# A change to a kernel

A Trainium2 kernel in raw Bass. Each change is traced through the code before it is run; then its result is given, and at the end why.

## The inputs

From the reference program:

~~~python
D_MODEL = 2048
BATCH = 1
SEQ = 256
DEPTH = 1
CTX_LEN = 256
GRID_W = 64
HEAD_DIM = 128
DA_HEADS = 8
DA_HALF = HEAD_DIM // 2
MLA_HEADS = 8
MLA_NOPE = 128
MLA_ROPE = 64
MLA_V = 128
Q_RANK = 384
KV_RANK = 256
ROPE_DIM = 64
ROPE_BASE = 10000.0
D_FF = 5632
CONV_W = 3
N_MOD = 6
EPS = 1e-6
Q_BLOCK = 128
DA_WIDTH = DA_HEADS * HEAD_DIM
MLA_WIDTH = MLA_HEADS * MLA_V
MIX_WIDTH = DA_WIDTH + MLA_WIDTH
MLA_QK = MLA_NOPE + MLA_ROPE
IN_WIDTH = 3 * DA_WIDTH + Q_RANK + KV_RANK + MLA_ROPE
DA_SCALE = 1.0 / math.sqrt(DA_HALF)
MLA_SCALE = 1.0 / math.sqrt(MLA_QK)
DEPTH_2 = 2
DN_QK_HEADS = 8
DN_V_HEADS = 16
DN_DK = 128
DN_DV = 128
DN_CONV = 4
DN_CHUNK = 64
SW_HEADS = 8
SW_PATTERNS = ((128, 1), (512, 4), (2048, 16))
SW_GROUPS = 3
SW_BLOCK = 128
ROPE_THETA = 500000.0
ROPE_DIM_2 = HEAD_DIM // 4
SC_WIDTH = 3072
SC_CONV = 3
A_Q = DN_QK_HEADS * DN_DK
A_K = DN_QK_HEADS * DN_DK
A_V = DN_V_HEADS * DN_DV
A_Z = A_V
B_Q = SW_GROUPS * SW_HEADS * HEAD_DIM
B_Z = B_V
def setup_inputs(seed=0):
    out = dict(first_inputs(seed))
    for name, value in second_inputs(seed + 1).items():
        if name != "x":
            out[name + "_2"] = value
    return out
def setup_inputs(seed=0):
    import zlib
    import numpy as np
    out = dict(_drawn_inputs(seed))
    spreads = {}
    factors = {'norm1_w': 4.827,
     'q_norm_w': 8.0,
     'kv_norm_w': 8.0,
     'lambda_q1': 4.41,
     'lambda_q2': 64.0,
     'lambda_k2': 3.883,
     'subln_w': 3.724,
     'conv_b': 8.0,
     'norm2_w': 4.902}
    for name, (base, spread) in spreads.items():
        noise = np.random.default_rng([zlib.crc32(name.encode()), seed]).standard_normal(out[name].shape)
        drawn = base * np.exp(spread * noise) if base else spread * noise
        out[name] = __import__('jax').numpy.asarray(drawn.astype(out[name].dtype))
    for name, factor in factors.items():
        out[name] = (out[name] * factor).astype(out[name].dtype)
    return out
~~~

## The kernel

This version passes the check below. Parts that the changes do not touch are left out, as marked.

~~~python
import math
from contextlib import ExitStack
import numpy as np
import concourse.bass as bass
from concourse import mybir
F32 = mybir.dt.float32
F32R = mybir.dt.float32r
ALU = mybir.AluOpType
ACT = mybir.ActivationFunctionType
AX = mybir.AxisListType.X
P = 128
SEQ = 256
TILES = SEQ // P
D = 2048
KT = D // P
CHUNK = 512
CT = CHUNK // P
GROUP = 4
RING = 4
EPS = 1e-6
HEADS = 8
HD = 128
HALF = HD // 2
DA_W = HEADS * HD
NOPE, ROPE, VD = 128, 64, 128
Q_RANK, KV_RANK = 384, 256
OFF_K, OFF_V, OFF_CQ = DA_W, 2 * DA_W, 3 * DA_W
OFF_CKV = OFF_CQ + Q_RANK
OFF_KR = OFF_CKV + KV_RANK
IN_W = OFF_KR + ROPE
# ... lines 31 to 61 left out
N_PROJ = 40
def k_groups(n_k, n_groups):
    cuts = [n_k * g // n_groups for g in range(n_groups + 1)]
    out = [(a, b - a) for a, b in zip(cuts, cuts[1:])]
    assert all(0 < n <= GROUP for _, n in out)
    return out
class Count:
    def __init__(self, engine, sem):
        self.engine, self.sem, self.n, self.loop_at = engine, sem, 0, None
# ... lines 71 to 73 left out
        i, first, per_turn, start = self.loop_at
# ... lines 75 to 77 left out
    def done(self, instruction):
        self.n += 1
        instruction.then_inc(self.sem, 1)
        if self.loop_at is None:
# ... lines 82 to 92 left out
def at(v, i, step):
    return v if i is None else v + i * step
def build_program(nc, A, out):
    with ExitStack() as ctx:
        sems = {}
        def sem(name):
            if name not in sems:
                sems[name] = ctx.enter_context(nc.semaphore(name))
            return sems[name]
# ... lines 102 to 104 left out
        def place(name, shape, dt=F32, at=None):
            size = (int(np.prod(shape[1:])) * 4 + 31) // 32 * 32
            off = top[0] if at is None else at
            if at is None:
# ... lines 109 to 119 left out
        raw = [place(f"raw{s}", [P, GROUP, CHUNK]) for s in range(RING)]
        w_hi = [place(f"w_hi{s}", [P, GROUP, CHUNK], F32R) for s in range(RING)]
        w_lo = [place(f"w_lo{s}", [P, GROUP, CHUNK], F32R) for s in range(RING)]
        A0 = top[0]
        a_hi = place("a_hi", [P, KT, SEQ], F32R)
        a_lo = place("a_lo", [P, KT, SEQ], F32R)
# ... lines 126 to 140 left out
        condf = place("condf", [P, KT, 2])
# ... lines 142 to 150 left out
        m1 = col[:, pos:pos + 2 * KT].rearrange("p (k j) -> p k j", j=2)
        sh1 = col[:, pos + 2 * KT:pos + 4 * KT].rearrange("p (k j) -> p k j", j=2)
        pos += 4 * KT
# ... lines 154 to 161 left out
        pieces, accs = N_PROJ, 0
        def layer(name, w, chunks, n_k, n_groups, k0=0, both=False):
            nonlocal pieces, accs
            layers[name] = Layer(w, chunks, k_groups(n_k, n_groups), pieces, accs, k0, both)
            pieces, accs = layers[name].p1, layers[name].c1
        layer("wo", A["w_o"][0], 4, KT, 4)
        layer("up0", A["w_up"][0], 12, KT, 4)
        layer("down0", A["w_down"][0], 4, 24, 8, k0=0)
        layer("up1", A["w_up"][0], 10, KT, 4)
        layer("down1", A["w_down"][0], 4, 20, 8, k0=24)
        hyb = A["hyb_w_in_2"][0]
        for name, chunks in HYBRID:
            layer(name, hyb, chunks, KT, 4)
        layer("hout", A["hyb_w_out_2"][0], 4, 24, 8)
        layer("scin", A["sc_w_in_2"][0], 4 * SC_W // CHUNK, KT, 4)
        layer("scout", A["sc_w_out_2"][0], 4, SC_KT, 8)
        def dram(name, shape):
            return nc.dram_tensor(name, shape, F32, kind="Internal").ap()
        MOD = dram("mod_rows", (2, ADA_COLS, CHUNK))
        PROJ = dram("proj", (2 * SEQ, IN_W))
        PQ = dram("proj_q", (SEQ, HEADS * (NOPE + ROPE)))
        PKV = dram("proj_kv", (2 * SEQ, HEADS * (NOPE + VD)))
# ... lines 184 to 192 left out
        def load_piece(sp, L, p, kt, n_k, c_at, ncols=CHUNK, i=None, step=0):
            s = p % RING
            if p >= N_PROJ + RING or i is not None:
                sp.wait_ge(sem("lo_done"), at(p - RING + 1, i, step))
            k = (L.k0 + kt) * P
            sp.dma_start(raw[s][:, 0:n_k, 0:ncols],
                         L.w[k:k + n_k * P, bass.ds(c_at, ncols)].rearrange("(k p) n -> p k n", p=P)
                         ).then_inc(sem(f"landed{s}"), 16)
        def load_chunk(sp, L, n, c_at, ncols=CHUNK, i=None, step=0, skip=0):
            for g, (kt, n_k) in enumerate(L.groups):
                if g >= skip:
                    load_piece(sp, L, L.p0 + n * L.per + g, kt, n_k, c_at, ncols, i, step)
        def split_hi(act, L, n, g, ncols=CHUNK, i=None, step=0):
            p, n_k = L.p0 + n * L.per + g, L.groups[g][1]
            s = p % RING
            act.wait_ge(sem(f"landed{s}"), at(16 * (p // RING + 1 - LAND0[s]), i, step * 16 // RING))
            act.wait_ge(sem("piece_used"), at(p - RING + 1, i, step))
            nc.scalar.activation(w_hi[s][:, 0:n_k, 0:ncols], raw[s][:, 0:n_k, 0:ncols], ACT.Copy
                                 ).then_inc(sem("hi_done"), 1)
        def split_lo(dve, L, n, g, ncols=CHUNK, i=None, step=0):
            p, n_k = L.p0 + n * L.per + g, L.groups[g][1]
            s = p % RING
            dve.wait_ge(sem("hi_done"), at(p + 1, i, step))
            nc.vector.tensor_tensor(w_lo[s][:, 0:n_k, 0:ncols], raw[s][:, 0:n_k, 0:ncols],
                                    w_hi[s][:, 0:n_k, 0:ncols].bitcast(F32), ALU.subtract
                                    ).then_inc(sem("lo_done"), 1)
# ... lines 219 to 228 left out
        def wait_acc_free(pe, c, i=None, cstep=0):
            if c // 2 > 0 or i is not None:
                pe.wait_ge(sem(f"acc_free{c % 2}"), at(c // 2, i, cstep // 2))
        def matmul_chunk(pe, L, n, c, acts, ncols=CHUNK, i=None, step=0, cstep=0, hooks={}):
            for j in range(len(acts)):
                wait_acc_free(pe, c + j, i, cstep)
            for g, (kt0, n_k) in enumerate(L.groups):
# ... lines 236 to 239 left out
                pe.wait_ge(sem("lo_done"), at(p + 1, i, step))
                for k in range(n_k):
                    kt = kt0 + k
                    for j, (hi, lo) in enumerate(acts):
                        for t in range(TILES):
                            o = ps[:, acc_pair(c + j) + t, 0:ncols]
                            h, l = hi(kt, t), lo(kt, t)
                            nc.tensor.matmul(o, h, w_hi[s][:, k, 0:ncols], start=kt == 0, stop=False)
                            nc.tensor.matmul(o, h, w_lo[s][:, k, 0:ncols], start=False, stop=False)
                            last = nc.tensor.matmul(o, l, w_hi[s][:, k, 0:ncols], start=False,
                                                    stop=kt == L.groups[-1][0] + L.groups[-1][1] - 1)
                last.then_inc(sem("piece_used"), 1)
            if "end" in hooks:
                hooks["end"]()
        def chunk_done(eng, L, n, i=None, step=0):
            eng.wait_ge(sem("piece_used"), at(L.p0 + (n + 1) * L.per, i, step))
        def tile_of(buf, first=0):
            return lambda kt, t: buf[:, first + kt, t * P:(t + 1) * P]
        RAW_PROJ = 2
        LAND0 = [N_PROJ // RING - N_PROJ // RAW_PROJ] * RAW_PROJ + [N_PROJ // RING] * (RING - RAW_PROJ)
        N_FIRST = N_ADA * RING
        ADA_RING = 5
        LATE_ORDER = tuple(part * ADA_COLS + c for part in (3, 4, 2) for c in range(ADA_COLS))
        N_LATE = len(LATE_ORDER)
# ... lines 264 to 270 stand in the diff
        BH, BL = B0 + KT * SEQ * 4, B0 + (MIX_KT + KT) * SEQ * 4
        ada_ring = [raw[2], raw[3], place("ada_h", [P, GROUP, CHUNK], at=W0 + 3 * PIECE_BYTES),
                    place("ada_l", [P, GROUP, CHUNK], at=W0 + 7 * PIECE_BYTES), place("ada_b", [P, GROUP, CHUNK], at=BH)]
        ctx_in = [place("ctx_in0", [P, D], at=W0 + 2 * PIECE_BYTES), place("ctx_in1", [P, D], at=W0 + 6 * PIECE_BYTES)]
        put_l = region(BL, X0)
        mrow = [put_l(f"mrow{i}", [P, CHUNK]) for i in range(2)]
        diag_c = put_l("diag_c", [P, TILES, P])
        scol = put_l("scol", [P, CT, 2])
        condr = put_l("condr", [P, KT, 2])
        run = [place(f"run{i}", [P, CHUNK], at=S0 + (2 * TILES + i) * CHUNK * 4) for i in range(2)]
        gate_rows = [place("gate_rows1", [P, CHUNK], at=base), place("gate_rows2", [P, CHUNK], at=W0 + 3 * PIECE_BYTES)]
        z_x = place("z_x", [P, KT, SEQ], at=A0 + KT * SEQ * 4)
        z_c = place("z_c", [P, KT, SEQ], at=B0 + MIX_KT * SEQ * 4)
        def ada_load(sp, n):
            if n >= ADA_RING:
                sp.wait_ge(sem("ada_used"), n - ADA_RING + 1)
            sp.dma_start(ada_ring[n % ADA_RING][:], A["pack_ada"][ADA_ORDER[n // RING], n % RING]
                         ).then_inc(sem(f"ada_in{n % ADA_RING}"), 16)
        def ada_sp(sp):
            sp.dma_start(condr[:], A["pack_cond"]).then_inc(sem("cond_in"), 16)
            ada_load(sp, 0)
            sp.dma_start(X[:, 0, :], A["x"][0, 0:P, :]).then_inc(sem("x_in"), 16)
            sp.dma_start(ident[:], A["const_ident"]).then_inc(sem("cols_in"), 16)
            sp.dma_start(sel2[:], A["const_sel2"]).then_inc(sem("cols_in"), 16)
            sp.dma_start(sel4[:], A["const_sel4"]).then_inc(sem("cols_in"), 16)
            ada_load(sp, 1)
            sp.dma_start(X[:, 1, :], A["x"][0, P:2 * P, :]).then_inc(sem("x_in"), 16)
            sp.dma_start(col[:, 0:N_PACKED], A["pack_cols"]).then_inc(sem("cols_in"), 16)
# ... lines 299 to 305 stand in the diff
                    proj_load(sp, dense_after[n])
        def ada_first(pe, n):
            M, g = n // RING, n % RING
            if n == 0:
                pe.wait_ge(sem("act_once"), 1)
                pe.wait_ge(sem("consts"), 1)
            if g == 0 and M >= 2:
                pe.wait_ge(sem("mrow"), M - 1)
            pe.wait_ge(sem(f"ada_in{n % ADA_RING}"), 16 * (n // ADA_RING + 1))
            for k in range(GROUP):
                last = nc.tensor.matmul(ps[32 * k:32 * k + 2, 4 + M % 2, :], condf[:, g * GROUP + k, :],
                                        ada_ring[n % ADA_RING][:, k, :], start=g == 0, stop=g == RING - 1)
            last.then_inc(sem("ada_used"), 1)
        def ada_total(pe, M):
            pe.wait_ge(sem("mrow"), M + 1)
            if M == 0:
                pe.wait_ge(sem("cols_in"), 16 * 4)
# ... lines 323 to 327 left out
        def ada_copy(dve, M):
            dve.wait_ge(sem("ada_used"), RING * (M + 1))
            if M >= 2:
                dve.wait_ge(sem("msum"), M - 1)
            nc.vector.tensor_copy(mrow[M % 2][:], ps[:, 4 + M % 2, :]).then_inc(sem("mrow"), 1)
        def ada_out(dve, chain, M):
            part, c = divmod(ADA_ORDER[M], ADA_COLS)
            kt = slice(c * CT, (c + 1) * CT)
            dve.wait_ge(sem("msum"), M + 1)
            both = ps[:, 6, 0:2 * CT].rearrange("p (b j) -> p b j", j=2)
            def pair(v):
                return v[:, kt].unsqueeze(2).to_broadcast([P, CT, 2])
            if part == 1:
                nc.vector.tensor_tensor(scol[:], both, pair(C["b_s1"]), ALU.add).then_inc(sem("cols_out"), 1)
                dve.wait_ge(sem("cols_out"), M + 1)
                chain.done(nc.vector.scalar_tensor_tensor(m1[:, kt, :], scol[:], 1.0, pair(C["norm1_w"]), ALU.add, ALU.mult))
            else:
                nc.vector.tensor_tensor(sh1[:, kt, :], both, pair(C["b_sh1"]), ALU.add).then_inc(sem("cols_out"), 1)
                dve.wait_ge(sem("cols_out"), M + 1)
        def z_place(j):
            quarter, r = divmod(j, 4)
            return r >= 2, quarter * CT + 2 * (r % 2)
# ... lines 350 to 365 left out
        def z_copy(act, j):
            act.wait_ge(sem("flip_t"), j + 1)
            nc.scalar.activation(z_tile(j).rearrange("p k s -> p (k s)"), ps[:, 7, :], ACT.Copy).then_inc(sem("z_done"), 1)
        def h_split(j):
            of_ctx, kt = z_place(j)
            return (b_hi if of_ctx else a_hi)[:, kt:kt + 2, :], (b_lo if of_ctx else a_lo)[:, kt:kt + 2, :]
        def h_form(dve, j):
            of_ctx, kt = z_place(j)
            dve.wait_ge(sem("z_done"), j + 1)
            if j >= 2:
                dve.wait_ge(sem("flip_lo"), j - 1)
            for k in range(2):
                last = nc.vector.tensor_scalar(tmp_f(j)[:, k, :], z_tile(j)[:, k, :], m1[:, kt + k, int(of_ctx):int(of_ctx) + 1],
                                               sh1[:, kt + k, int(of_ctx):int(of_ctx) + 1], ALU.mult, ALU.add)
            last.then_inc(sem("flip_f"), 1)
        def h_low(dve, j):
            hi, lo = h_split(j)
            dve.wait_ge(sem("flip_hi"), j + 1)
            nc.vector.tensor_tensor(lo, tmp_f(j), hi.bitcast(F32), ALU.subtract).then_inc(sem("flip_lo"), 1)
        def h_high(act, j):
# ... lines 386 to 399 stand in the diff
            nc.scalar.activation(condf[:], condr[:], ACT.Silu).then_inc(sem("act_once"), 1)
            act.wait_ge(sem("x_in"), 32)
            act.wait_ge(sem("consts"), 1)
# ... lines 403 to 431 stand in the diff
            ada_out(dve, chain, 0)
# ... lines 433 to 449 stand in the diff
                 "mix2": MIX_KT // 2, "n4": KT // 2}
        def flips_before(name):
            return sum(list(FLIPS.values())[:list(FLIPS).index(name)])
        def wait_rms(eng, name):
            eng.wait_ge(sem("norm_rms"), NORMS.index(name) + 1)
        def wait_diag(eng, name):
            eng.wait_ge(sem("norm_diag"), DIAGS.index(name) + 1)
        def wait_flipped(eng, name):
            eng.wait_ge(sem("flip_lo"), flips_before(name) + FLIPS[name])
        def norm_stats_act(act, name, srcs, n_ch, s_at):
            for t, src in enumerate(srcs):
                nc.scalar.activation(sq_scratch(n_ch), src, ACT.Square, accum_out=stat[:, s_at + t:s_at + t + 1]
                                     ).then_inc(sem("norm_ss"), 1)
                act.wait_ge(sem("norm_ss"), TILES * NORMS.index(name) + t + 1)
            nc.scalar.activation(stat[:, s_at:s_at + len(srcs)], stat[:, s_at:s_at + len(srcs)], ACT.Sqrt,
                                 bias=C["eps"], scale=1.0 / n_ch).then_inc(sem("norm_rms"), 1)
        sq = place("sq_scratch", [P, D], at=S0)
        def sq_scratch(n):
            return sq[:, 0:n]
        def norm_diag_dve(dve, name, n, s_at, chain, diag=diag):
# ... lines 470 to 486 left out
        def flip_hooks(pe, L, name, src, right, first_wait, ready=None):
# ... lines 488 to 495 left out
            def pairs_for(g):
                kt, n_k = L.groups[min(g, L.per - 1)]
                return (kt + n_k + 1) // 2
            def before(g):
# ... lines 500 to 502 left out
                pe.wait_ge(sem("flip_lo"), flips_before(name) + pairs_for(g))
            return {g: (lambda g=g: before(g)) for g in range(L.per)}
        def flip_dve(dve, name, n_pairs, scale, shift, hi, lo):
            m = flips_before(name)
            def low(j):
                dve.wait_ge(sem("flip_hi"), m + j + 1)
                nc.vector.tensor_tensor(lo[:, 2 * j:2 * j + 2, :], tmp_f(j), hi[:, 2 * j:2 * j + 2, :].bitcast(F32),
                                        ALU.subtract).then_inc(sem("flip_lo"), 1)
            for j in range(n_pairs):
                dve.wait_ge(sem("flip_t"), m + j + 1)
                if j >= 2:
                    dve.wait_ge(sem("flip_lo"), m + j - 1)
                for k in range(2):
# ... lines 516 to 518 left out
                    if shift is None:
                        last = nc.vector.tensor_scalar(f, src, scale(kt), None, ALU.mult)
                    else:
                        last = nc.vector.tensor_scalar(f, src, scale(kt), shift(kt), ALU.mult, ALU.add)
                last.then_inc(sem("flip_f"), 1)
                if j >= 1:
                    low(j - 1)
            low(n_pairs - 1)
        def flip_act(act, name, n_pairs, hi):
            for j in range(n_pairs):
                act.wait_ge(sem("flip_f"), flips_before(name) + j + 1)
                nc.scalar.activation(hi[:, 2 * j:2 * j + 2, :], tmp_f(j), ACT.Copy).then_inc(sem("flip_hi"), 1)
        def tmp_f(j):
            return tmp[:, j % 2, :].rearrange("p (k s) -> p k s", k=2)
        def c_of(name, first=0):
            return lambda kt: C[name][:, first + kt:first + kt + 1]
        W_IN, W_UQ, W_UKV = A["w_in"][0], A["w_uq"][0], A["w_ukv"][0]
        UQ_N = HEADS * (NOPE + ROPE) // 4
        PROJ_X, PQ_X = PROJ[SEQ:2 * SEQ], PQ
# ... lines 538 to 546 stand in the diff
                  "uq": [(0, Q_RANK // P)]}
        PIECES = [(K0, 0), (K0, 1), (K0, 2), (QL, 0), (QL, 1), (K0, 3), (QL, 2), (QL, 3)] + [
            (j, g) for j in range(KL, len(CHUNKS)) for g in range(len(GROUPS[CHUNKS[j][0]]))]
        assert len(PIECES) == N_PROJ
        ENDS = [max(p for p, (j, g) in enumerate(PIECES) if j == k) + 1 for k in range(len(CHUNKS))]
        ACC = [sum(2 if ch[4] else 1 for ch in CHUNKS[:j]) for j in range(len(CHUNKS))]
        X_STORED = [sum(ch[5] is not None for ch in CHUNKS[:j]) for j in range(len(CHUNKS) + 1)]
        C_STORED = [sum(ch[4] for ch in CHUNKS[:j]) for j in range(len(CHUNKS) + 1)]
        lat_hi = [place(f"lat_hi{m}", [P, SEQ], F32R, at=BH + m * SEQ * 4) for m in range(7)]
        lat_lo = [place(f"lat_lo{m}", [P, SEQ], F32R, at=BL + m * SEQ * 4) for m in range(7)]
# ... lines 557 to 563 stand in the diff
            kt, n_k = GROUPS[kind][g]
            return w[kt * P:(kt + n_k) * P, c0:c0 + ncols].rearrange("(k p) n -> p k n", p=P), n_k, ncols
        def proj_load(sp, p):
            src, n_k, ncols = piece(p)
            if p >= RAW_PROJ:
                sp.wait_ge(sem("lo_done"), p - RAW_PROJ + 1)
            sp.dma_start(raw[p % RAW_PROJ][:, 0:n_k, 0:ncols], src).then_inc(sem(f"landed{p % RAW_PROJ}"), 16)
        def late_slot(n):
            return raw[2 + n % LATE_SLOTS // 2][:, 2 * (n % 2):2 * (n % 2) + 2, :]
        def late_load(sp, n):
            if n < LATE_SLOTS:
                sp.wait_ge(sem("ada_used"), N_FIRST - 1 + n // 2)
            else:
                sp.wait_ge(sem("late_used"), n - LATE_SLOTS + 1)
            M, r = divmod(n, UNITS)
            sp.dma_start(late_slot(n), A["pack_ada"][LATE_ORDER[M], r // 2][:, 2 * (r % 2):2 * (r % 2) + 2, :]
                         ).then_inc(sem(f"late_in{n % LATE_SLOTS}"), 16)
        def units_after(p):
            first = sum(LATE_AFTER[:p])
            return range(first, first + LATE_AFTER[p])
        def late_ends(p):
            return [n // UNITS for n in units_after(p) if n % UNITS == UNITS - 1] if 0 <= p < N_PROJ else []
        def proj_sp(sp):
# ... lines 587 to 589 left out
            for p in range(3, N_PROJ):
                if p + RAW_PROJ < N_PROJ:
# ... lines 592 to 595 left out
            sp.wait_ge(sem("lo_done"), N_PROJ)
# ... lines 597 to 601 left out
        def proj_hi(act, p):
            _, n_k, ncols = piece(p)
            s = p % RING
            if p == 2:
                act.wait_ge(sem("flip_t"), KT)
            if p == 3:
                act.wait_ge(sem("ada_used"), 29)
            act.wait_ge(sem(f"landed{p % RAW_PROJ}"), 16 * (p // RAW_PROJ + 1))
            if p >= RING:
                act.wait_ge(sem("piece_used"), p - RING + 1)
            nc.scalar.activation(w_hi[s][:, 0:n_k, 0:ncols], raw[p % RAW_PROJ][:, 0:n_k, 0:ncols], ACT.Copy
                                 ).then_inc(sem("hi_done"), 1)
        def proj_lo(dve, p):
            _, n_k, ncols = piece(p)
            s = p % RING
            if p == 2:
                dve.wait_ge(sem("flip_t"), KT)
            if p == 3:
                dve.wait_ge(sem("ada_used"), 29)
            dve.wait_ge(sem("hi_done"), p + 1)
            nc.vector.tensor_tensor(w_lo[s][:, 0:n_k, 0:ncols], raw[p % RAW_PROJ][:, 0:n_k, 0:ncols],
                                    w_hi[s][:, 0:n_k, 0:ncols].bitcast(F32), ALU.subtract).then_inc(sem("lo_done"), 1)
        def proj_pair(c):
            return 2 * (c % 3)
        def proj_free(c):
            return sem(f"proj_free{c % 3}"), c // 3 + 1
        def store_act(act, j):
            kind, _, c0, w, both, dst = CHUNKS[j]
            c = ACC[j]
            act.wait_ge(sem("piece_used"), ENDS[j])
            if X_STORED[j]:
                act.wait_ge(sem("stored_x"), 16 * X_STORED[j])
            if j == KL:
                act.wait_ge(sem("flip_t"), LAT0 + 3)
            if j == V0:
                act.wait_ge(sem("flip_t"), LAT0 + 7)
            nc.scalar.activation(stg[0][:, :, 0:w], ps[:, proj_pair(c):proj_pair(c) + 2, 0:w], ACT.Copy
                                 ).then_inc(proj_free(c)[0], 1)
            act.wait_ge(*proj_free(c))
            if kind == "lat_q":
                return
            first = KV_RANK if kind == "lat_kv" else 0
            x_rows = dst[SEQ:2 * SEQ] if both else dst
            act.dma_start(tok(x_rows[:, c0 + first:c0 + w]), stg[0][:, :, first:w]).then_inc(sem("stored_x"), 16)
            if both:
                act.wait_ge(*proj_free(c + 1))
                act.dma_start(tok(dst[0:SEQ, c0 + first:c0 + w]), stg[1][:, :, first:w]).then_inc(sem("stored_c"), 16)
        def store_dve(dve, j):
            _, _, _, w, both, _ = CHUNKS[j]
            c = ACC[j] + 1
            if both:
                dve.wait_ge(sem("piece_used"), ENDS[j])
                if C_STORED[j]:
                    dve.wait_ge(sem("stored_c"), 16 * C_STORED[j])
                if j == V0:
                    dve.wait_ge(sem("flip_t"), LAT0 + 7)
                nc.vector.tensor_copy(stg[1][:, :, 0:w], ps[:, proj_pair(c):proj_pair(c) + 2, 0:w]).then_inc(proj_free(c)[0], 1)
# ... lines 659 to 682 left out
        def lat_flip(pe, ms):
            pe.wait_ge(sem("lat_scaled"), 1 if ms[0] < 3 else 2)
            if ms[0]:
                pe.wait_ge(sem("flip_f"), LAT0 + ms[0])
            for k, m in enumerate(ms):
                for t in range(TILES):
                    last = nc.tensor.transpose(ps[:, 7, (k * TILES + t) * P:(k * TILES + t + 1) * P], lat_source(m, t)[0], ident[:])
                last.then_inc(sem("flip_t"), 1)
        def lat_low(dve, m):
            dve.wait_ge(sem("flip_hi"), LAT0 + m + 1)
            nc.vector.tensor_tensor(lat_lo[m][:], lat_f[m % 2][:], lat_hi[m][:].bitcast(F32), ALU.subtract
                                    ).then_inc(sem("flip_lo"), 1)
        def lat_evict(dve, ms):
            for k, m in enumerate(ms):
                _, name, r = lat_source(m, 0)
                dve.wait_ge(sem("flip_t"), LAT0 + ms[-1] + 1)
                if m >= 2:
                    dve.wait_ge(sem("flip_lo"), LAT0 + m - 1)
# ... lines 701 to 704 left out
        def lat_high(act, ms):
            for m in ms:
                act.wait_ge(sem("flip_f"), LAT0 + m + 1)
                nc.scalar.activation(lat_hi[m][:], lat_f[m % 2][:], ACT.Copy).then_inc(sem("flip_hi"), 1)
        def proj_act(act):
            for p in range(4, N_PROJ + 4):
                for j in range(len(CHUNKS)):
                    if ENDS[j] + 3 == p:
                        store_act(act, j)
                        if j in (QL, KL):
                            lat_stats(act, j == QL)
                if p < N_PROJ:
                    proj_hi(act, p)
                if p - 2 in LAT_AT:
                    lat_high(act, LAT_AT[p - 2])
        def late_unit(dve, chain, n):
# ... lines 721 to 724 left out
            for k in range(2):
# ... lines 726 to 728 left out
                elif k == 0:
# ... lines 730 to 733 left out
        def late_total(pe, M):
            pe.wait_ge(sem("late_used"), UNITS * (M + 1))
            part, c = divmod(LATE_ORDER[M], ADA_COLS)
            if part == 2:
                last = nc.tensor.matmul(ps[0:CT, 7, :], sel4[:, c, :], run[M % 2][:], start=c == 0, stop=c == ADA_COLS - 1)
            else:
                pe.wait_ge(sem("cols_out"), N_ADA + M)
                for b in range(CT):
                    last = nc.tensor.matmul(ps[:, 6, 2 * b:2 * b + 2], run[M % 2][:, b * P:(b + 1) * P], sel4[:, 0, 0:2],
                                            start=True, stop=True)
            last.then_inc(sem("msum"), 1)
# ... lines 745 to 766 left out
        def proj_dve(dve, chain):
            dve.wait_ge(sem("flip_lo"), KT)
            for p in range(4, N_PROJ + 4):
                for j in range(len(CHUNKS)):
                    if ENDS[j] + 3 == p:
                        store_dve(dve, j)
                        if j in (QL, KL):
                            lat_scale(dve, chain, j == QL)
                if p < N_PROJ:
                    proj_lo(dve, p)
                if p - 2 in LAT_AT:
                    lat_evict(dve, LAT_AT[p - 2])
                for M in late_ends(p - 4):
                    late_out(dve, chain, M)
                if p < N_PROJ:
                    for n in units_after(p):
                        late_unit(dve, chain, n)
        def tile_list(tiles, first, k0=0):
            return lambda kt, t: tiles[first + kt][:, t * P:(t + 1) * P]
        def proj_acts(kind):
            if kind == "uk":
                return [(tile_list(lat_hi, f), tile_list(lat_lo, f)) for f in (3, 5)]
# ... lines 789 to 815 stand in the diff
                        o = ps[:, proj_pair(ACC[j] + i) + t, 0:ncols]
                        h, l = hi(kt, t), lo(kt, t)
# ... lines 818 to 829 stand in the diff
        q_in = [put(f"q_in{i}", [P, TILES, NOPE + ROPE]) for i in range(2)]
        k_in = [put(f"k_in{i}", [P, n_keys, HD]) for i in range(2)]
        v_in = [put(f"v_in{i}", [P, n_keys, HD]) for i in range(2)]
        qT = [put(f"qT{i}", [P, SEQ]) for i in range(2)]
        qrT = [put(f"qrT{i}", [P, SEQ]) for i in range(2)]
        kT = [put(f"kT{i}", [P, CHUNK]) for i in range(2)]
        krT = put("krT", [P, CHUNK])
        ex = [put(f"ex{i}", [P, 2, CHUNK]) for i in range(2)]
        wt = [put(f"wt{i}", [P, CHUNK]) for i in range(2)]
        wT = [put(f"wT{i}", [P, n_keys, P]) for i in range(2)]
        o_all = put_a("o_all", [P, TILES, D])
        rope_c = put_a("rope_c", [P, TILES, HD])
        rope_s = put_a("rope_s", [P, TILES, HD])
        rm = [put_a(f"rope_m{i}", [P, 2, TILES * HD]) for i in range(2)]
        kr_in = put_a("kr_in", [P, n_keys, ROPE])
        lam_in = put_a("lam_in", [P, 4, HALF])
        mx = [put_a(f"mx{i}", [P, 8]) for i in range(2)]
# ... lines 847 to 849 left out
        def ev(v, i):
            return v if i is None else v + i * 2
        def ev2(v, i):
            return v if i is None else v + i * 4
        def head_col(h, i, width):
            return h * width if i is None else h * width + i * (2 * width)
        def att_load_qk(eng, h, i=None):
            par = h % 2
            if h < HEADS:
                w = head_col(h, i, HD)
                w = w if i is None else eng.snap(w)
                srcs = (PROJ[SEQ:2 * SEQ, bass.ds(w, HD)], PROJ[:, OFF_K:][:, bass.ds(w, HD)])
                dsts = (q_in[par][:, :, 0:HD], k_in[par][:])
            else:
                wq, wk = head_col(h - HEADS, i, NOPE + ROPE), head_col(h - HEADS, i, NOPE + VD)
                if i is not None:
                    wq, wk = eng.snap(wq), eng.snap(wk)
                srcs = (PQ[:, bass.ds(wq, NOPE + ROPE)], PKV[:, bass.ds(wk, NOPE)])
                dsts = (q_in[par][:], k_in[par][:])
            for d, s_ in zip(dsts, srcs):
                eng.dma_start(d, tok(s_)).then_inc(sem(f"at_qk_in{par}"), 16)
        def att_load_v(sp, h, i=None):
            if h < HEADS:
                w = head_col(h, i, HD)
                src = PROJ[:, OFF_V:][:, bass.ds(w if i is None else sp.snap(w), HD)]
            else:
                w = head_col(h - HEADS, i, NOPE + VD)
                src = PKV[:, NOPE:][:, bass.ds(w if i is None else sp.snap(w), VD)]
# ... lines 878 to 902 left out
        def g2_total(pe):
            pe.wait_ge(sem("late_used"), N_UNITS + KT)
# ... lines 905 to 909 left out
        def att_sp(sp):
# ... lines 911 to 916 left out
            sp.dma_start(kr_in[:], tok(PROJ[:, OFF_KR:OFF_KR + ROPE])).then_inc(sem("at_tab"), 16)
# ... lines 918 to 923 left out
            for h in range(2, 2 * HEADS):
                att_load_v(sp, h)
                if h + 2 < KT:
                    g2_load(sp, h + 2)
            for g, (kt, n_k) in enumerate(WO.groups):
                sp.wait_ge(sem("late_used"), N_UNITS + KT - RING + g + 1)
                load_piece(sp, WO, WO.p0 + g, kt, n_k, 0)
        def rotate(chain, name, parts, i=None):
# ... lines 932 to 949 left out
        def att_rope(pool, chain, h, i=None):
            par = h % 2
            pool.wait_ge(sem(f"at_qk_in{par}"), at(32 * (h // 2 + 1), i, 32))
            if h >= 1 or i is not None:
# ... lines 954 to 964 left out
        def att_flip(pe, h, i=None):
            par = h % 2
            pe.wait_ge(sem("at_roped"), ev(h + 1, i))
            if h >= 1 or i is not None:
# ... lines 969 to 1025 left out
        def over_heads(eng, emit, chain=None, per=0):
# ... lines 1027 to 1104 left out
        def att_max(dve, chain, u, i=None):
# ... lines 1106 to 1112 left out
        def att_weights(dve, chain, u, i=None):
# ... lines 1114 to 1240 left out
        def up_copy(act, q, n, i=None):
# ... lines 1242 to 1244 left out
            if done >= 1 or i is not None:
                act.wait_ge(sem(f"ff_flip{n % 2}"), at(done, i, 1))
            if q == 1 and n == 0 and i is None:
# ... lines 1248 to 1251 left out
        def up_flip(pe, q, n, i=None):
# ... lines 1253 to 1255 left out
            if done >= 1 or i is not None:
# ... lines 1257 to 1262 left out
        def up_conv(dve, chain, q, j, i=None):
            done = ff_pair(q, j)
            dve.wait_ge(sem("ff_flip0"), at(done + 1, i, 1))
            if done >= 1 or i is not None:
                dve.wait_ge(sem("ff_lo"), at(done, i, 1))
            kt = FF_PARTS[q][0] + j * CT if i is None else i * CT + (FF_PARTS[q][0] + j * CT)
# ... lines 1269 to 1291 left out
        def b_tiles(buf, j, i):
            a = j * CT if i is None else i * CT + j * CT
            return buf[:, bass.ds(a, CT), :]
        def up_hi(act, q, j, i=None):
            if j == 0 and i is None and q == 1:
# ... lines 1297 to 1303 left out
        def up_pe(pe, q, hooks={}):
# ... lines 1305 to 1307 left out
            with pe.Fori(1, L.chunks // 2) as i:
                kw = dict(i=i, step=2 * L.per, cstep=2)
                matmul_chunk(pe, L, 0, L.c0, [hx], hooks={2: lambda: up_flip(pe, q, -2, i), "end": lambda: up_flip(pe, q, -1, i)}, **kw)
                matmul_chunk(pe, L, 1, L.c0 + 1, [hx], **kw)
        def up_act(act, q, skip, first_hook=None):
# ... lines 1313 to 1315 left out
            with act.Fori(1, L.chunks // 2) as i:
                kw = dict(i=i, step=2 * L.per)
# ... lines 1318 to 1321 left out
        def up_dve(dve, chain, q, skip, first_hooks={}):
# ... lines 1323 to 1325 left out
            with dve.Fori(1, L.chunks // 2) as i:
                kw = dict(i=i, step=2 * L.per)
# ... lines 1328 to 1381 left out
        S_GT = HYB_NAMES.index("gates")
# ... lines 1383 to 1391 left out
        def in_columns(s):
# ... lines 1393 to 1395 left out
            if s in CONV_AT:
                return CONV_AT.index(s) * CHUNK, CHUNK
            m = RAW_ORDER[RAW_AT.index(s)]
# ... lines 1399 to 1473 left out
        def cv_flip(pe, s):
            n = CONV_AT.index(s)
# ... lines 1476 to 1499 left out
        def cv_conv(dve, chain, s):
            n = CONV_AT.index(s)
# ... lines 1502 to 1507 left out
        def cv_silu(act, s):
            act.wait_ge(sem("cv_conv"), CONV_AT.index(s) + 1)
            nc.scalar.activation(ff, ff, ACT.Silu).then_inc(sem("cv_silu"), 1)
        def cv_back(pe, s):
            n = CONV_AT.index(s)
# ... lines 1513 to 1519 left out
        def cv_out(dve, s):
            dve.wait_ge(sem("cv_back"), CONV_AT.index(s) + 1)
            nc.vector.tensor_copy(stg[s % 2][:], ps[:, 6:8, :]).then_inc(sem("cv_out"), 1)
        def cv_store(act, s):
            n = CONV_AT.index(s)
            act.wait_ge(sem("cv_out"), n + 1)
            act.dma_start(tok(CONV[:, n * CHUNK:(n + 1) * CHUNK]), stg[s % 2][:]).then_inc(sem(f"hy_stored{s % 2}"), 16)
        def qk_squares(act, s):
            n = CONV_AT.index(s)
# ... lines 1529 to 1535 left out
        def raw_store(act, s):
            L, n = HYB[s]
            m = RAW_ORDER[RAW_AT.index(s)]
# ... lines 1539 to 1548 left out
        def hyb_act_at(act, s, g):
# ... lines 1550 to 1566 left out
            if blk_head(q, 4) is not None:
                blk_copy(act, blk_head(q, 4))
            if blk_head(q, 5) is not None:
                blk_exp(act, blk_head(q, 5))
            if blk_head(q, 7) is not None:
# ... lines 1572 to 1580 left out
        def hyb_dve_at(dve, chain, s, g, steps):
# ... lines 1582 to 1596 left out
            if blk_head(q, 6) is not None:
                blk_masked(dve, chain, blk_head(q, 6))
            if blk_head(q, 4) is not None:
                blk_diff(dve, chain, blk_head(q, 4))
            if q == Q_END - 2:
                for _ in steps:
# ... lines 1603 to 1609 left out
            if SOLVE_SLOW <= q < SOLVE_FULL and q % 2 or q >= SOLVE_FULL:
                next(steps, None)
            if q >= SOLVE_FULL:
                next(steps, None)
        def hyb_dve(dve, chain):
            steps = solve_steps(dve, chain)
            for s, (L, n) in enumerate(HYB):
                for g in range(4):
                    hyb_dve_at(dve, chain, s, g, steps)
                    if s or g == 3:
                        split_lo(dve, L, n, g, in_columns(s)[1])
        def hyb_pe_at(pe, s, g):
# ... lines 1622 to 1630 left out
            if blk_head(q, 2) is not None:
                blk_prod(pe, blk_head(q, 2))
            if blk_head(q, 0) is not None:
# ... lines 1634 to 1928 left out
        def joint_sp(sp):
# ... lines 1930 to 1932 left out
            sp.wait_ge(sem("piece_used"), HO.p0)
# ... lines 1934 to 1954 left out
        def dl_scale(pool, h):
# ... lines 1956 to 1968 left out
            if h == 2:
                pool.wait_ge(sem("piece_used"), HO.p0)
# ... lines 1971 to 2048 left out
        BANK_ORDER = FIRST_FILLS[:4] + [f for s in range(SLOTS) for part in fills_in(s) for f in part]
        def bank_free(pe, fill):
            n = BANK_ORDER.index(fill)
            if n == 0:
                pe.wait_ge(sem("cv_out"), len(CONV_AT))
            else:
                kind = BANK_ORDER[n - 1][0]
                pe.wait_ge(sem(f"{kind}_T"), sum(f[0] == kind for f in BANK_ORDER[:n]))
        def fill_pe(pe, fill):
            kind, h, part = fill
            (sw_flip if kind == "sw" else dl_flip)(pe, h, part)
# ... lines 2060 to 2134 left out
        def fill_act(act, fill):
            kind, h, part = fill
            at_ = BANK_ORDER.index(fill)
            before = sum(f[0] == kind for f in BANK_ORDER[:at_])
            act.wait_ge(sem(f"{kind}_flip"), before + 1)
            if kind == "sw":
# ... lines 2141 to 2239 left out
        def joint_dve(dve, chain):
            for s in range(SLOTS):
# ... lines 2242 to 2244 left out
                if s == 0:
                    dve.wait_ge(sem("piece_used"), HO.p0)
# ... lines 2247 to 2306 left out
        def sc_c(act, i=None):
            chunk_done(act, SI, 0, i, SB)
            if i is not None:
# ... lines 2310 to 2315 left out
        def sc_b(act, i=None):
            chunk_done(act, SI, 2, i, SB)
            if i is not None:
                act.wait_ge(sem("sc_flip"), i)
            nc.scalar.activation(stg[1][:], sc_acc(2), ACT.Copy).then_inc(sc_freed(2), 1)
        def sc_z(act, i):
            act.wait_ge(sem("piece_used"), at(SI.p0, i, SB))
# ... lines 2323 to 2326 left out
        def sc_flip(pe, i, first=False):
# ... lines 2328 to 2352 left out
        def sc_act(act):
            def turn(i, first_skip=0):
                kw = dict(i=i, step=SB)
                split_chunk(split_hi, act, SI, 0, skip=first_skip, hooks={} if i is None else {3: lambda: sc_z(act, i)}, **kw)
                split_chunk(split_hi, act, SI, 1, hooks={3: lambda: sc_c(act, i)}, **kw)
                split_chunk(split_hi, act, SI, 2, hooks={} if i is None else {1: lambda: sc_hi(act, i)}, **kw)
# ... lines 2359 to 2362 left out
        def sc_dve(dve, chain):
            def turn(i, first_skip=0):
                kw = dict(i=i, step=SB)
                split_chunk(split_lo, dve, SI, 0, skip=first_skip, hooks={} if i is None else {"end": lambda: sc_bz(dve, i)}, **kw)
                split_chunk(split_lo, dve, SI, 1, hooks={} if i is None else {3: lambda: sc_conv(dve, chain, i)}, **kw)
                h = {3: lambda: sc_u(dve, i)}
                if i is not None:
# ... lines 2370 to 2377 left out
        def sc_pe(pe, first_hooks):
            def turn(i):
                kw = dict(i=i, step=SB, cstep=4)
                for n in range(4):
                    h = {1: lambda: sc_flip(pe, i)} if n == 1 and i is not None else {}
                    if n == 0 and i is None:
# ... lines 2384 to 2386 left out
            with pe.Fori(1, 2) as i:
                kw = dict(i=i, step=SB, cstep=4)
# ... lines 2389 to 2449 left out
        def _(act):
# ... lines 2451 to 2456 left out
            flip_act(act, "mix", KT // 2, b_hi)
# ... lines 2458 to 2462 left out
            flip_act(act, "n2", KT // 2, a_hi)
# ... lines 2464 to 2472 left out
            flip_act(act, "n3", KT // 2, a_hi)
# ... lines 2474 to 2480 left out
            flip_act(act, "n4", KT // 2, a_hi)
# ... lines 2482 to 2486 left out
        def _(dve):
# ... lines 2488 to 2492 left out
            flip_dve(dve, "mix", KT // 2, lambda kt: C["subln_w"] if kt < HEADS else 1.0, None, b_hi, b_lo)
# ... lines 2494 to 2497 left out
            flip_dve(dve, "n2", KT // 2, c_of("m2"), c_of("sh2"), a_hi, a_lo)
# ... lines 2499 to 2506 left out
            flip_dve(dve, "n3", KT // 2, c_of("norm_w_2"), None, a_hi, a_lo)
# ... lines 2508 to 2513 left out
            flip_dve(dve, "n4", KT // 2, c_of("norm_w_2", 16), None, a_hi, a_lo)
# ... lines 2515 to 2565 left out
def packed(inputs):
# ... lines 2567 to 2573 left out
    ada = np.asarray(inputs["w_ada"])[0].reshape(RING, GROUP, P, N_MOD * D // CHUNK, CHUNK).transpose(3, 0, 2, 1, 4)
    return {"pack_ada": np.ascontiguousarray(ada), "pack_cols": np.concatenate([columns(parts[name]) for name, _ in PACKED_COLS], 1), "pack_cond": cond}
def kernel(**inputs):
# ... lines 2577 to 2580 left out
    for name, a in {**inputs, **constants(), **packed(inputs)}.items():
        a = np.ascontiguousarray(a)
        arrays[f"in_{name}"] = a
        aps[name] = nc.dram_tensor(f"in_{name}", a.shape, mybir.dt.from_np(a.dtype), kind="ExternalInput").ap()
    out = nc.dram_tensor("out_0", (1, SEQ, D), F32, kind="ExternalOutput").ap()
# ... lines 2586 to 2588 left out
~~~

## The check

Each version is built for the chip and then run in the instruction-level simulator with its race detector on. The run must end, and the outputs must be finite and agree with the reference within bounds. A version can fail by a data race, a semaphore race, a deadlock, NaN or inf, wrong values, a read of memory that it has not written, or a refusal by the build. The simulator fills memory that was never written with NaN and refuses most reads of bytes that still belong to an earlier tile. The race detector takes semaphore waits and drains, with what follows from them, as order. Queue order serves between TensorE's matmuls and transposes, except in the row-tile case below; on another engine it does not order a compute instruction's write after an earlier compute instruction's read, whatever the distance. It also counts as data races, when nothing orders them, two engines on one PSUM bank and 32-partition quadrant, reads included; two matmuls from different row tiles of one tiling mode into one bank and quadrant; and two Pool instructions in which different Q7 cores both read or both write the same 16 partitions, the cores being counted from each operand's start partition. A wait on an engine's compute instruction covers its earlier compute instructions. Most reads of SBUF or PSUM bytes last written under another tensor's name are refused, padding included.

## Change 1, to the kernel above

~~~diff
--- before.py
+++ after.py
@@ -264,7 +264,7 @@
         UNITS = KT // 2
         N_UNITS = N_LATE * UNITS
         LATE_SLOTS = 4
-        LATE_AFTER = [0] * 4 + [1] * 4 + [2] * 4 + [4] * 4 + [2] * 4 + [1] * 4 + [2] * 4 + [5] * 4 + [2] * 4 + [5] * 4
+        LATE_AFTER = [0] * 4 + [1] * 4 + [3] * 4 + [4] * 4 + [2] * 4 + [2] * 4 + [1] * 4 + [5] * 4 + [2] * 4 + [4] * 4
         assert sum(LATE_AFTER) == N_UNITS and len(LATE_AFTER) == N_PROJ
         W0 = base + RING * GROUP * CHUNK * 4
         PIECE_BYTES = GROUP * CHUNK * 4
@@ -299,7 +299,7 @@
             for t in range(TILES):
                 ada_load(sp, 2 + t)
                 sp.dma_start(ctx_in[t][:], A["ctx"][0, t * P:(t + 1) * P, :]).then_inc(sem("ctx_in"), 16)
-            dense_after = {10: 0, 16: 1, 24: 2, 30: 3}
+            dense_after = {10: 0, 16: 1, 24: 2, 28: 3}
             for n in range(2 + TILES, N_FIRST):
                 ada_load(sp, n)
                 if n in dense_after:
@@ -386,14 +386,17 @@
             act.wait_ge(sem("flip_f"), j + 1)
             nc.scalar.activation(h_split(j)[0], tmp_f(j), ACT.Copy).then_inc(sem("flip_hi"), 1)
         def ada_pe(pe):
+            steps = [(p, k) for p in range(3) for k in range(GROUP)]
+            step_after = dict(zip((15, 16, 17, 18, 20, 21, 22, 23, 27, 28, 29, 30), steps))
             for n in range(N_FIRST):
-                if n in (14, 21, 28):
-                    proj_piece(pe, (14, 21, 28).index(n))
                 ada_first(pe, n)
                 if n % RING == 0 and n:
                     ada_total(pe, n // RING - 1)
                 if 8 <= n < 8 + KT:
                     z_flip(pe, n - 8)
+                if n in step_after:
+                    p, k = step_after[n]
+                    proj_piece(pe, p, (k,))
             ada_total(pe, N_ADA - 1)
         def ada_act(act):
             act.wait_ge(sem("cond_in"), 16)
@@ -403,29 +406,44 @@
             norm_stats_act(act, "n1", [X[:, t, :] for t in range(TILES)], D, 0)
             act.wait_ge(sem("ctx_in"), 32)
             norm_stats_act(act, "n1c", [ctx_in[t][:] for t in range(TILES)], D, 2)
-            for j in range(4):
-                z_copy(act, j)
-            for quarter in range(3):
-                proj_hi(act, quarter)
-                for j in range(4 * quarter, 4 * quarter + 4):
-                    h_high(act, j)
-                for j in range(4 + 6 * quarter, min(10 + 6 * quarter, KT)):
-                    z_copy(act, j)
-            proj_hi(act, 3)
-            for j in range(12, KT):
-                h_high(act, j)
+            z_copy(act, 0)
+            for quarter in range(4):
+                q = 4 * quarter
+                if quarter == 0:
+                    for j in range(1, 4):
+                        z_copy(act, j)
+                        h_high(act, j - 1)
+                    h_high(act, 3)
+                    proj_hi(act, 0)
+                    for j in range(4, 9):
+                        z_copy(act, j)
+                elif quarter == 1:
+                    for j in range(4, 8):
+                        h_high(act, j)
+                        if j < 7:
+                            z_copy(act, j + 5)
+                    proj_hi(act, 1)
+                    for j in range(12, KT):
+                        z_copy(act, j)
+                else:
+                    if quarter == 3:
+                        proj_hi(act, 3)
+                    for j in range(q, q + 4):
+                        h_high(act, j)
+                    if quarter == 2:
+                        proj_hi(act, 2)
         def ada_dve(dve, chain):
             for b in (4, 5):
                 nc.vector.memset(ps[:, b, :], 0.0)
             nc.vector.memset(C["eps"], EPS)
             nc.vector.memset(C["zero"], 0.0)
             nc.vector.memset(sub02, LAMBDA_INIT).then_inc(sem("consts"), 1)
-            def quarter_of(q):
-                for j in range(4 * q, 4 * q + 4):
+            def forms(first, last):
+                for j in range(first, last):
                     h_form(dve, j)
-                    if j > 4 * q:
+                    if j > first:
                         h_low(dve, j - 1)
-                h_low(dve, 4 * q + 3)
+                h_low(dve, last - 1)
             ada_copy(dve, 0)
             dve.wait_ge(sem("cols_in"), 16 * 4)
             norm_diag_dve(dve, "n1", TILES, 0, chain)
@@ -433,17 +451,27 @@
             ada_copy(dve, 1)
             norm_diag_dve(dve, "n1c", TILES, 2, chain, diag_c)
             ada_out(dve, chain, 1)
-            for q in range(4):
-                if q:
-                    ada_copy(dve, 2 * q)
-                    ada_out(dve, chain, 2 * q)
-                    ada_copy(dve, 2 * q + 1)
-                    ada_out(dve, chain, 2 * q + 1)
-                if q == 3:
-                    proj_lo(dve, 3)
-                quarter_of(q)
-                if q < 3:
-                    proj_lo(dve, q)
+            forms(0, 3)
+            ada_copy(dve, 2)
+            forms(3, 4)
+            ada_out(dve, chain, 2)
+            proj_lo(dve, 0)
+            ada_copy(dve, 3)
+            ada_out(dve, chain, 3)
+            forms(4, 8)
+            ada_copy(dve, 4)
+            proj_lo(dve, 1)
+            ada_out(dve, chain, 4)
+            ada_copy(dve, 5)
+            ada_out(dve, chain, 5)
+            forms(8, 12)
+            proj_lo(dve, 2)
+            ada_copy(dve, 6)
+            ada_out(dve, chain, 6)
+            ada_copy(dve, 7)
+            ada_out(dve, chain, 7)
+            proj_lo(dve, 3)
+            forms(12, KT)
         NORMS = ("n1", "n1c", "n2", "fn", "n3", "n4", "ln")
         DIAGS = ("n1", "n1c", "n2", "n3", "n4")
         FLIPS = {"h": KT, "lat": 7, "mix": KT // 2, "n2": KT // 2, "n3": KT // 2,
@@ -538,9 +566,8 @@
         CHUNKS = (
             ("in", W_IN, OFF_K, CHUNK, True, PROJ), ("lat_q", W_IN, OFF_CQ, Q_RANK, False, None),
             ("lat_kv", W_IN, OFF_CKV, KV_RANK + ROPE, True, PROJ), ("in", W_IN, OFF_V, CHUNK, True, PROJ),
-            *[("uk", W_UKV, n * CHUNK, CHUNK, True, PKV) for n in range(4)],
-            *[("uq", W_UQ, n * UQ_N, UQ_N, False, PQ) for n in range(4)],
-            ("in", W_IN, 0, CHUNK, False, PROJ_X), ("in", W_IN, OFF_K + CHUNK, CHUNK, True, PROJ),
+            ("in", W_IN, 0, CHUNK, False, PROJ_X), *[("uk", W_UKV, n * CHUNK, CHUNK, True, PKV) for n in range(4)],
+            *[("uq", W_UQ, n * UQ_N, UQ_N, False, PQ) for n in range(4)], ("in", W_IN, OFF_K + CHUNK, CHUNK, True, PROJ),
             ("in", W_IN, CHUNK, CHUNK, False, PROJ_X), ("in", W_IN, OFF_V + CHUNK, CHUNK, True, PROJ))
         K0, QL, KL, V0 = range(4)
         GROUPS = {"in": k_groups(KT, 4), "lat_q": k_groups(KT, 4), "lat_kv": k_groups(KT, 4), "uk": [(0, KV_RANK // P)],
@@ -557,7 +584,7 @@
         lat_f = [place(f"lat_f{i}", [P, SEQ], at=b + 7 * SEQ * 4) for i, b in enumerate((BH, BL))]
         lat_junk = place("lat_junk", [P, CHUNK], at=BL + 5 * SEQ * 4)
         LAT0 = flips_before("lat")
-        LAT_AT = {10: (0, 1), 11: (2,), 13: (3, 4), 14: (5, 6)}
+        LAT_AT = {10: (0, 1), 11: (2,), 14: (3, 4), 15: (5, 6)}
         def piece(p):
             j, g = PIECES[p]
             kind, w, c0, ncols, both, _ = CHUNKS[j]
@@ -789,27 +816,28 @@
             if kind == "uq":
                 return [(tile_list(lat_hi, 0), tile_list(lat_lo, 0))]
             return [(tile_of(a_hi), tile_of(a_lo)), (tile_of(b_hi), tile_of(b_lo))]
-        def proj_piece(pe, p):
+        def proj_piece(pe, p, steps=None):
             j, g = PIECES[p]
             kind, _, _, ncols, both, _ = CHUNKS[j]
             groups = GROUPS[kind]
             kt0, n_k = groups[g]
             acts = proj_acts(kind)[0:2 if both else 1]
-            if p in LAT_AT:
-                lat_flip(pe, LAT_AT[p])
-            for M in late_ends(p - 1):
-                late_total(pe, M)
-            if g == 0:
-                for c in range(ACC[j], ACC[j] + len(acts)):
-                    if c >= 3:
-                        pe.wait_ge(proj_free(c)[0], c // 3)
-            if j in (K0, QL):
-                pe.wait_ge(sem("flip_lo"), 4 * (g + 1))
-            if kind in ("uk", "uq"):
-                pe.wait_ge(sem("flip_lo"), LAT0 + 7)
-            pe.wait_ge(sem("lo_done"), p + 1)
+            if steps is None or 0 in steps:
+                if p in LAT_AT:
+                    lat_flip(pe, LAT_AT[p])
+                for M in late_ends(p - 2):
+                    late_total(pe, M)
+                if g == 0:
+                    for c in range(ACC[j], ACC[j] + len(acts)):
+                        if c >= 3:
+                            pe.wait_ge(proj_free(c)[0], c // 3)
+                if j in (K0, QL):
+                    pe.wait_ge(sem("flip_lo"), 4 * (g + 1))
+                if kind in ("uk", "uq"):
+                    pe.wait_ge(sem("flip_lo"), LAT0 + 7)
+                pe.wait_ge(sem("lo_done"), p + 1)
             s = p % RING
-            for k in range(n_k):
+            for k in range(n_k) if steps is None else steps:
                 kt = kt0 + k
                 for i, (hi, lo) in enumerate(acts):
                     for t in range(TILES):
@@ -818,12 +846,14 @@
                         nc.tensor.matmul(o, h, w_hi[s][:, k, 0:ncols], start=kt == 0, stop=False)
                         nc.tensor.matmul(o, h, w_lo[s][:, k, 0:ncols], start=False, stop=False)
                         last = nc.tensor.matmul(o, l, w_hi[s][:, k, 0:ncols], start=False, stop=kt == groups[-1][0] + groups[-1][1] - 1)
-            last.then_inc(sem("piece_used"), 1)
+            if k == n_k - 1:
+                last.then_inc(sem("piece_used"), 1)
         def proj_pe(pe):
             for p in range(3, N_PROJ):
                 proj_piece(pe, p)
-            for M in late_ends(N_PROJ - 1):
-                late_total(pe, M)
+            for p in range(N_PROJ - 2, N_PROJ):
+                for M in late_ends(p):
+                    late_total(pe, M)
         put = region(B0, X0)
         put_a = region(A0, B0)
         n_keys = 2 * TILES
~~~

### Trace

1. The hunks, in order.
- `LATE_AFTER`: units of late work per projection piece; sums and piece ends move.
- `dense_after`: the load of piece 3 into `raw[1]` follows ada load 28, not 30.
- `ada_pe`: pieces 0, 1, 2 are cut into single-k steps after given n; banks 0-3.
- `ada_act`: new order of `z_copy`, `h_high`, `proj_hi`.
- `ada_dve`: new order of `forms`, `ada_copy`, `ada_out`, `proj_lo`.
- `CHUNKS`: the ("in", W_IN, 0) chunk moves before the uk chunks.
- `LAT_AT`: pairs (3,4) and (5,6) move to pieces 14 and 15.
- `proj_piece` and `proj_pe`: a `steps` argument, late totals two pieces after their last unit, `piece_used` only at the last k.

2. Counts. The old list is 4*(0+1+2+4+2+1+2+5+2+5) = 96; the new is 4*(0+1+3+4+2+2+1+5+2+4) = 96. N_UNITS = 12*8 = 96. The assert holds, and the length is 40.

3. Piece steps. `step_after` has 12 keys and 12 steps. Step k=0 carries all waits and k=1..3 follow it on TensorE in program order. Piece 0: kt 0 has start=True and later kt do not. Between the steps, `ada_first` writes banks 4/5, totals bank 6 and flips bank 7, while K0 uses `proj_pair` 0 and 2, banks 0-3. No zero region of an open group is cleared. `piece_used` rises once, at k=3.

4. Can the first quarter lock? PE n=11 issues `z_flip(3)`; n=12 issues `ada_total(2)`, needing mrow 3. DVE gives that in `ada_copy(2)` after forms(0,3), whose last low needs flip_hi 3. ACT runs z1,h0,z2,h1,z3,h2; z3 needs only flip 3, before n=12. Then `forms(3,4)` needs h3, which follows on ACT. `proj_hi(0)` needs the piece loaded after ada 10. `proj_lo(0)` follows, so the n=15 step with flip_lo 4 and lo_done 1 proceeds.

5. Middle. n=16: `ada_total(3)` needs mrow 4, given by `ada_copy(3)` on ada_used 16 from `ada_first(15)`. Then `z_flip(8)` feeds z8, after which ACT starts h4. h7 comes after z11, flipped at n=19. `ada_copy(4)` needs ada_used 20, also n=19, and precedes total 4 at n=20. The piece 1 step after n=20 needs flip_lo 8 and lo_done 2; `forms(4, 8)` and `proj_lo(1)` supply them, with data loaded after ada 16. If `ada_total(M)` in the omitted lines also waits on the previous `ada_out`, outs 2 to 6 still precede totals 3 to 7 in DVE's order.

6. Last quarter. z12..z15 come from n=20..23, before h8. `proj_hi(2)` waits flip_t 16, met at n=23. `proj_lo(2)` precedes `ada_copy(6)`; the step after n=27 needs flip_lo 12 and lo_done 3, both supplied without n=28. `ada_copy(6)` uses ada_used 28, already reached by `ada_first(27)`. Total 6 then receives mrow 7. `ada_copy(7)` needs ada_used 32, reached before the final `ada_total(7)`.

7. Does the earlier load of piece 3 block SP? It waits lo_done 2, from `proj_lo(1)`, which needs ada_used no higher than 20. Loads 29-31 behind it do proceed. `w_hi[3]` and `w_lo[3]` overlay ada slots 2 and 3, last used by n=27 and 28; `act.wait_ge(sem("ada_used"), 29)` and its DVE twin cover them.

8. Buffers. `tmp_f(j)` is rewritten after flip_lo j-1, hence after high and low of j-2. `z_tile(j)` shares the low-half region, but low j waits flip_hi j+1, which follows flip_f j+1 and the forms. Does piece 3 meet `ada_copy(7)` in banks 4/5? `ada_total(7)` waits mrow 8 ahead of it on PE. That closes the collision.

9. New piece order: V0 is 12-15, the moved chunk 16-19, uk 20-23, uq 24-27. ACC: V0 5, moved 7, uk 8-15, uq 16-19. Piece 12 with c=6 needs c=3 stored at ACT p=15; hi(14) needs load 14, on lo_done 13. Piece 16 needs c=4, stored by DVE at 15. Piece 21 needs c=7 and c=8, stored at ACT 23 and 24; load 23 needs lo(21) only. Stores use computed `X_STORED`, so the counts move along. The final column set is unchanged.

10. Latent flips. `lat_scale` for KL runs at DVE p=15 and `lat_flip(14)` waits for it. `lat_flip(15)` waits flip_f from evict(3,4) at DVE p=16, before that iteration's units. The V0 stores at 19 wait LAT0+7, so the staging source survives. uk starts at 20, with the last evict at 17.

11. Late totals. Ends: M0 at piece 9, M1 11, M2 13, M3 15, M4 19, M5 23, M6 28, M7 30, M8 31, M9 35, M10 37, M11 39. Totals are two pieces later. Unit 24 at p=14 rewrites run[1] and needs M1's total at 13; piece 12's store does not need that unit. Unit 32 at p=16 needs the total at 15, whose flip is released by the evict earlier in p=16. M3's total at 17 needs late_out M2, also p=17, which needs only the total at 15.

12. Tight late places. Unit 64 at p=30 needs M6's total at the start of PE piece 30; lo(30) is already past. Unit 72 at p=32 needs M7's total at PE 32, which needs cols_out from late_out M6. DVE issues that late_out in p=32 before the units. Total M10 is at 39, and the closing loop over 38 and 39 catches M11. The waits inside `late_unit` are omitted; old totals could already trail a rewrite, so nothing printed suggests a missing one. SP's interleave and the attention loads' waits are also omitted.

13. No cycle, collision or lost increment emerges. The riskiest new access is late unit 72 against M7's total; `for M in late_ends(p - 4):` running before `units_after(p)` lets that total come before the unit. The forecast is a pass, with residual risk in the omitted SP order.

Verdict before the run: it passes the check (chance of passing: 81 in 100).

### Result

The version passed the check. It also gave the right result on a Trainium2 chip.

## Why change 1 passed

A near version deadlocked:

~~~text
DeadlockException: Deadlock detected!
simulate(): machine quiescent with 21 timeline(s) still parked — deadlock:
  core 0 I-1769: parked on SemWait { wait: SyncWait { sync_type: semaphore, id: 121, ant_name: Some("at_tab"), wait_mode: sem_ge_imm, wait_value: Some(112), wait_reg: None }, receive_overhead_ns: 35 }
  core 0 I-2230: parked on SemWait { wait: SyncWait { sync_type: semaphore, id: 187, ant_name: Some("flip_t"), wait_mode: sem_ge_imm, wait_value: Some(13), wait_reg: None }, receive_overhead_ns: 8 }
[cut]
~~~

From that version to this one:

~~~diff
--- before.py
+++ after.py
@@ -421,7 +421,8 @@
                     for j in range(4, 8):
                         h_high(act, j)
-                        z_copy(act, j + 5)
+                        if j < 7:
+                            z_copy(act, j + 5)
                     proj_hi(act, 1)
-                    for j in range(13, KT):
+                    for j in range(12, KT):
                         z_copy(act, j)
                 else:
@@ -459,6 +460,6 @@
             ada_out(dve, chain, 3)
             forms(4, 8)
+            ada_copy(dve, 4)
             proj_lo(dve, 1)
-            ada_copy(dve, 4)
             ada_out(dve, chain, 4)
             ada_copy(dve, 5)
~~~

The tight place is PE step n=20. There `ada_total(4)` waits for mrow 5 before `z_flip(12)` can raise flip_t to 13.

In this version ACT's last early copy in quarter 1 is z11, because of `if j < 7:`. `proj_hi(act, 1)` then runs without z12. DVE runs `ada_copy(dve, 4)` before `proj_lo(dve, 1)`, on ada_used 20 from `ada_first(19)`.

The near version copied z12 before `proj_hi(act, 1)` and placed `proj_lo(dve, 1)` before `ada_copy(dve, 4)`. That closed a ring:
- ACT at z12 waits for flip_t 13.
- PE waits in `ada_total(4)` for mrow 5.
- DVE waits in `proj_lo(1)` for hi_done 2.
- hi_done 2 comes from `proj_hi(1)`, queued behind z12 on ACT.

The message's parked wait on flip_t with value 13 is likely `z_copy(act, 12)`. The at_tab 112 wait is likely downstream, and the rest is cut.

By the printed waits either edit alone opens the ring; neither was run separately. The deciding rule comes from the code: a wait is satisfiable only if its producer does not stand behind that wait through the engines' program orders.

The trace in hindsight. The forecast was right. Step 5 decided it: ACT needs only z11 before h7, and "`ada_copy(4)` needs ada_used 20, also n=19, and precedes total 4 at n=20". It never placed `proj_hi(1)` against z12, the other half of the ring, and step 13 named late unit 72 as riskiest. The late ends in step 11 recount as given. Step 5 left a possible `ada_total` wait conditional, and step 12 rested on omitted waits in `late_unit`, the SP interleave and the attention loads; the pass settles those for this version.

To carry over. When copies, conversions and evictions are interleaved anew across in-order queues, write the ring at each tight step: for every early copy, check that its producer is not behind a total whose evict waits for work queued after that copy.
